# A change to a kernel

A Trainium2 kernel in Tile. Each change is traced through the code before it is run; then its result is given, and at the end why.

## The inputs

From the reference program:

~~~python
D_MODEL = 2048
BATCH = 1
SEQ = 256
DEPTH = 1
FOX_HEADS = 8
FOX_HEAD_DIM = 128
FOX_WIDTH = FOX_HEADS * FOX_HEAD_DIM
NSA_HEADS = 8
NSA_KV_GROUPS = 2
NSA_HPG = NSA_HEADS // NSA_KV_GROUPS
NSA_QK_DIM = 192
NSA_V_DIM = 128
NSA_WIDTH = NSA_HEADS * NSA_V_DIM
CMP_BLOCK = 32
CMP_STRIDE = 16
CMP_HIDDEN = 256
SEL_BLOCK = 64
SEL_TOPK = 16
SEL_LOCAL = 2
FORCE_SCORE = 1.0e4
WINDOW = 512
Q_BLOCK = 128
SEL_Q_CHUNK = 32
KV_K = NSA_KV_GROUPS * NSA_QK_DIM
KV_V = NSA_KV_GROUPS * NSA_V_DIM
D_FF = -(-(8 * D_MODEL) // (3 * 256)) * 256
RMS_EPS = 1e-6
IN_SPLITS = (FOX_WIDTH, FOX_WIDTH, FOX_WIDTH, FOX_HEADS,
             NSA_HEADS * NSA_QK_DIM, KV_K, KV_V, KV_K, KV_V, KV_K, KV_V,
             3 * NSA_HEADS, D_MODEL, D_MODEL)
D_IN = sum(IN_SPLITS)
kernel_name = "hybrid_fox_nsa_gated_parallel_block"
_drawn_inputs = setup_inputs
def setup_inputs(seed: int = 0) -> dict:
    key = jax.random.key(seed)
    ks = jax.random.split(key, 24)
    f32 = jnp.float32
    L = DEPTH
    def nrm(k, shape, fan_in):
        return jax.random.normal(k, shape, f32) * fan_in ** -0.5
    def gain(k, shape):
        return 1.0 + 0.02 * jax.random.normal(k, shape, f32)
    return {
        "x": jax.random.normal(ks[0], (BATCH, SEQ, D_MODEL), f32),
        "norm_attn": gain(ks[1], (L, D_MODEL)),
        "w_in": nrm(ks[2], (L, D_MODEL, D_IN), D_MODEL),
        "fox_f_bias": 3.0 + 0.1 * jax.random.normal(ks[3], (L, FOX_HEADS), f32),
        "fox_q_gain": gain(ks[4], (L, FOX_HEAD_DIM)),
        "fox_k_gain": gain(ks[5], (L, FOX_HEAD_DIM)),
        "nsa_q_gain": gain(ks[6], (L, NSA_QK_DIM)),
        "nsa_kc_gain": gain(ks[7], (L, NSA_QK_DIM)),
        "nsa_ks_gain": gain(ks[8], (L, NSA_QK_DIM)),
        "nsa_kw_gain": gain(ks[9], (L, NSA_QK_DIM)),
        "cmp_pe_k": 0.02 * jax.random.normal(ks[10], (L, CMP_BLOCK, NSA_QK_DIM), f32),
        "cmp_w1_k": nrm(ks[11], (L, CMP_BLOCK * NSA_QK_DIM, CMP_HIDDEN), CMP_BLOCK * NSA_QK_DIM),
        "cmp_w2_k": nrm(ks[12], (L, CMP_HIDDEN, NSA_QK_DIM), CMP_HIDDEN),
        "cmp_pe_v": 0.02 * jax.random.normal(ks[13], (L, CMP_BLOCK, NSA_V_DIM), f32),
        "cmp_w1_v": nrm(ks[14], (L, CMP_BLOCK * NSA_V_DIM, CMP_HIDDEN), CMP_BLOCK * NSA_V_DIM),
        "cmp_w2_v": nrm(ks[15], (L, CMP_HIDDEN, NSA_V_DIM), CMP_HIDDEN),
        "w_up_fox": nrm(ks[16], (L, FOX_WIDTH, D_MODEL), FOX_WIDTH),
        "w_up_nsa": nrm(ks[17], (L, NSA_WIDTH, D_MODEL), NSA_WIDTH),
        "w_out": nrm(ks[18], (L, D_MODEL, D_MODEL), D_MODEL),
        "norm_ffn": gain(ks[19], (L, D_MODEL)),
        "w_ffn_gate": nrm(ks[20], (L, D_MODEL, D_FF), D_MODEL),
        "w_ffn_up": nrm(ks[21], (L, D_MODEL, D_FF), D_MODEL),
        "w_ffn_down": nrm(ks[22], (L, D_FF, D_MODEL), D_FF),
    }
def setup_inputs(seed=0):
    import zlib
    import numpy as np
    out = dict(_drawn_inputs(seed))
    spreads = {}
    factors = {'norm_attn': 6.419,
     'fox_f_bias': 4.567,
     'fox_q_gain': 8.0,
     'fox_k_gain': 8.0,
     'nsa_q_gain': 8.0,
     'nsa_kc_gain': 8.0,
     'nsa_ks_gain': 8.0,
     'nsa_kw_gain': 8.0,
     'cmp_pe_k': 8.0,
     'cmp_pe_v': 43.274,
     'norm_ffn': 4.047}
    for name, (base, spread) in spreads.items():
        noise = np.random.default_rng([zlib.crc32(name.encode()), seed]).standard_normal(out[name].shape)
        drawn = base * np.exp(spread * noise) if base else spread * noise
        out[name] = __import__('jax').numpy.asarray(drawn.astype(out[name].dtype))
    for name, factor in factors.items():
        out[name] = (out[name] * factor).astype(out[name].dtype)
    return out
~~~

## The kernel

This version passes the check below. Parts that the changes do not touch are left out, as marked.

~~~python
from contextlib import ExitStack
import concourse.bass as bass
import concourse.tile as tile
from concourse import mybir
from concourse.masks import make_identity
from concourse._compat import with_exitstack
F32 = mybir.dt.float32
F32R = mybir.dt.float32r
AF = mybir.ActivationFunctionType
ALU = mybir.AluOpType
AX = mybir.AxisListType
P = 128
D = 2048
KB = D // P
T = 256
NT = T // P
# ... lines 17 to 19 left out
FH, FD = 8, 128
NH, DK, DV = 8, 192, 128
# ... lines 22 to 25 left out
RAW_BUFS, SPLIT_BUFS = 5, 4
LOAD_AHEAD, SPLIT_AHEAD = 8, 3
class Chunk:
    def __init__(self, src, nkb, n, mm, pre=None, done=None, need=None):
        self.src, self.nkb, self.n, self.mm = src, nkb, n, mm
        self.pre, self.done, self.need = pre, done, need
        self.raw = self.hi = self.lo = None
class Task:
    def __init__(self, gen):
        self.gen, self.wait, self.over = gen, 0, False
    def step(self):
        try:
            self.wait = next(self.gen) or 1
# ... lines 39 to 41 left out
def hybrid_block(ctx: ExitStack, tc: tile.TileContext, x, norm_attn, w_in, fox_f_bias,
# ... lines 43 to 46 left out
    (x, norm_attn, w_in, fox_f_bias, fox_q_gain, fox_k_gain, nsa_q_gain, nsa_kc_gain,
     nsa_ks_gain, nsa_kw_gain, cmp_pe_k, cmp_w1_k, cmp_w2_k, cmp_pe_v, cmp_w1_v, cmp_w2_v,
     w_up_fox, w_up_nsa, w_out, norm_ffn, w_ffn_gate, w_ffn_up, w_ffn_down, out) = (
        a[0] for a in (
            x, norm_attn, w_in, fox_f_bias, fox_q_gain, fox_k_gain, nsa_q_gain, nsa_kc_gain,
# ... lines 52 to 61 stand in the diff
    uid = [0]
# ... lines 63 to 76 stand in the diff
    vec = work.tile([46, P], F32, tag="pt", name="vec", bufs=2)
    nc.vector.memset(vec, 0.0)
    pek = work.tile([16, 384], F32, tag="p3", name="pek", bufs=2)
    pev = work.tile([32, P], F32, tag="p3", name="pev", bufs=2)
    fbias = const.tile([P, FH], F32, name="fbias")
    def load_vectors():
# ... lines 83 to 86 left out
        for j, g in enumerate((nsa_q_gain, nsa_kc_gain, nsa_ks_gain, nsa_kw_gain)):
            nc.sync.dma_start(vec[34 + j:35 + j, :], row(g[0:P]))
            for o in (0, DK - P):
                nc.sync.dma_start(vec[38 + j:39 + j, o:o + DK - P], row(g[P:DK]))
        nc.sync.dma_start(pek, cmp_pe_k.rearrange("(j i) d -> j (i d)", i=2))
        nc.sync.dma_start(pev, cmp_pe_v)
# ... lines 93 to 99 stand in the diff
    def spawn(gen):
        tk = Task(gen)
        tasks.append(tk)
        return tk
# ... lines 104 to 108 left out
    def slot():
        left = 2
        for tk in list(tasks):
            if tk.over:
                continue
            tk.wait -= 1
            if tk.wait <= 0 and left:
                tk.step()
                left -= 1
        tasks[:] = [tk for tk in tasks if not tk.over]
    def load(ch):
        ch.raw = wpool.tile([P, 1024], F32, tag="raw", name=nm("raw"), bufs=RAW_BUFS)
        eng = nc.scalar if ch is stream[0] else nc.sync
# ... lines 122 to 128 stand in the diff
        hi = wpool.tile([P, 1024], F32R, tag="hi", name=nm("hi"), bufs=SPLIT_BUFS)
        lo = wpool.tile([P, 1024], F32R, tag="lo", name=nm("lo"), bufs=SPLIT_BUFS)
        nc.scalar.activation(hi[:, :m], ch.raw[:, :m], AF.Copy)
        nc.vector.tensor_tensor(lo[:, :m], ch.raw[:, :m], hi[:, :m].bitcast(F32), op=ALU.subtract)
        ch.hi = hi[:, :m].rearrange("p (k n) -> p k n", k=ch.nkb)
        ch.lo = lo[:, :m].rearrange("p (k n) -> p k n", k=ch.nkb)
    def gemm(src, c0, n, nkb, stat, done, need=None, sizes=None):
        accs = []
        res = []
        kb1 = 0
        for w in sizes or [2] * (nkb // 2):
            kb0, kb1 = kb1, kb1 + w
            first, last = kb0 == 0, kb1 == nkb
            def pre(first=first):
                if first:
                    accs.extend(bank("acc") for _ in range(NT))
            def mm(ch, kb0=kb0, w=w, first=first, last=last):
                def one(t, j):
                    kb = kb0 + j
                    h, l = stat(kb, t, 0), stat(kb, t, 1)
                    o = accs[t][:, :n]
                    nc.tensor.matmul(o, h, ch.hi[:, j], start=first and j == 0, stop=False)
                    nc.tensor.matmul(o, h, ch.lo[:, j], start=False, stop=False)
                    nc.tensor.matmul(o, l, ch.hi[:, j], start=False, stop=last and j == w - 1)
                if last:
                    for t in range(NT):
                        for j in range(w):
                            one(t, j)
                else:
                    for j in range(w):
                        for t in range(NT):
                            one(t, j)
            fin = (lambda: done(accs)) if last else None
# ... lines 162 to 178 stand in the diff
            d = base[:, o:o + n]
            nc.gpsimd.iota(d, pattern=[[st_, n]], base=b, channel_multiplier=-1,
                           allow_small_or_imprecise_dtypes=True)
# ... lines 182 to 194 left out
    tp = bank("tp")
    for _ in range(12):
        nc.tensor.transpose(tp[:, 0:P], ident, ident)
    tp = bank("tp")
    nc.tensor.transpose(tp[:, 0:16], vna, ident[:16, :16])
    nc.vector.tensor_copy(vecT[:, 0:16], tp[:, 0:16])
    def vectors():
        tp = bank("tp")
# ... lines 203 to 207 left out
    def stat_of(tiles):
        return lambda kb, t, part: tiles[kb // 4][:, part, kb % 4, t * P:(t + 1) * P]
    def transpose_gain(dst, srcs, q, gcol):
        for k in range(4):
            b = bank("tp")[:, :T]
            c = q * 512 + k * P
            for t in range(NT):
                nc.tensor.transpose(b[:, t * P:(t + 1) * P], srcs[t][:, c:c + P], ident)
            g = vecT[:, gcol + q * 4 + k:gcol + q * 4 + k + 1]
            nc.scalar.activation(dst[:, 0, k], b, AF.Copy, scale=g)
            nc.vector.scalar_tensor_tensor(dst[:, 1, k], b, g, dst[:, 0, k].bitcast(F32),
                                           op0=ALU.mult, op1=ALU.subtract)
    def transpose_plain(dst, srcs):
        for t in range(NT):
            b = bank("tp")
            for j in range(4):
                nc.tensor.transpose(b[:, j * P:(j + 1) * P], srcs[t][:, j * P:(j + 1) * P], ident)
            b3 = b.rearrange("p (k c) -> p k c", k=4)
            hi = dst[:, 0, :, t * P:(t + 1) * P]
            nc.scalar.activation(hi, b3, AF.Copy)
            nc.vector.tensor_tensor(dst[:, 1, :, t * P:(t + 1) * P], b3, hi.bitcast(F32), op=ALU.subtract)
# ... lines 229 to 243 stand in the diff
                if t:
                    row_ssq(ss[:, 4 + q:5 + q], xs)
                else:
                    junk = wk([P, 512], "qs", 4)
                    nc.vector.tensor_tensor_reduce(out=junk, in0=xs, in1=xs, scale=1.0, scalar=0.0, op0=ALU.mult,
# ... lines 249 to 255 stand in the diff
        vectors()
        yield 3
        constants()
    spawn(x_norm())
# ... lines 260 to 276 stand in the diff
            nc.vector.tensor_scalar(cf[:, sl], r[:, sl], rx[:, t:t + 1], float(scale), op0=ALU.mult, op1=ALU.mult)
            q = wk([P, 512], "qs", 4)
            src = accs[t][:, c0:c0 + nh * dk].rearrange("p (h d) -> p h d", h=nh)
            q3 = q.rearrange("p (h d) -> p h d", d=P if dk == P else 2 * P)[:, :nh]
            nc.vector.tensor_tensor(q3[:, :, 0:dk], src, cf[:, sl].unsqueeze(2).to_broadcast([P, nh, dk]), op=ALU.mult)
# ... lines 282 to 288 left out
    def fox_qk(accs, dst, h0, scale, gcol):
        qs = yield from head_norm(accs, 0, 4, FD, scale)
# ... lines 291 to 308 left out
        nc.scalar.activation(da, a, AF.Copy, scale=vecT[:, VNA:VNA + 1])
        nc.scalar.activation(db, b, AF.Copy, scale=g)
# ... lines 311 to 314 left out
        ah, al, bh, bl = (k[:, groups, c:c + n] for k in (kah, kal, kbh, kbl[0:64]))
        nc.scalar.activation(ah, a, AF.Copy, scale=ga_)
        nc.scalar.activation(bh, b, AF.Copy, scale=gb_)
        nc.vector.scalar_tensor_tensor(al, a, ga_, ah.bitcast(F32), op0=ALU.mult, op1=ALU.subtract)
        nc.vector.scalar_tensor_tensor(bl, b[0:64], gb_[0:64], bh[0:64].bitcast(F32),
                                       op0=ALU.mult, op1=ALU.subtract)
    def nsa_qk(accs, c0, nh, scale, store):
        qs = yield from head_norm(accs, c0, nh, DK, scale)
# ... lines 323 to 339 left out
    vsw = const.tile([P, NT, 2, 2, DV], F32, name="vsw")
    vhl = const.tile([P, 2, 2, 2, DV], F32R, name="vhl")
    def v_split(j):
# ... lines 343 to 349 stand in the diff
            ext = tok[:, t, 640:896].rearrange("p (g d) -> p g d", g=2)
            put("v", ext[:, :, 0:64], g3[:, :, P:DK], t)
            put("v", ext[:, :, 64:P], g3[:, :, 0:64], t)
        st["xa", 0] = spawn(build_xa_k())
    def kv2(accs):
        tok = st["tok"]
# ... lines 356 to 375 left out
        nc.scalar.activation(e, e, AF.Exp, scale=-1.0)
# ... lines 377 to 387 left out
    def tok_transpose(y):
        tok, tT = st["tok"], st["tT"]
        b = bank("tp")
        for g in range(2):
            for t in range(NT):
                c = (g * DK, 640 + g * P, g * DK + 64, 384 + g * P)[y]
                nc.tensor.transpose(b[:, (g * 2 + t) * P:(g * 2 + t + 1) * P], tok[:, t, c:c + P], ident)
# ... lines 395 to 401 stand in the diff
        xa = st["xa_t"]
        for a in range(2):
            raw = wk([P, 8, 3, 30], "p3", 2)
            for g in range(2):
                for y, lo, hi, par in ((0, 0, P, 0), (1, 0, 64, 0), (1, 64, P, 1), (2, 0, P, 1)):
                    src = tT[lo:hi, y, g].rearrange("p (n j i) -> p j n i", j=8, i=2)[:, :, a:a + 15, par]
                    pe = vecT[lo:hi, VPK + 16 * y + 8 * a:VPK + 16 * y + 8 * a + 8]
# ... lines 409 to 415 stand in the diff
            xa[a] = xt
            yield 1
    def build_xa_v():
        yield 1
# ... lines 420 to 426 stand in the diff
                src = tT[:, 3, g].rearrange("p (n i) -> p i n", i=16)[:, :, a:a + 15]
                pe = vecT[:, VPV + 16 * a:VPV + 16 * a + 16]
                nc.vector.tensor_tensor(raw[:, :, g * 15:(g + 1) * 15], src,
                                        pe.unsqueeze(2).to_broadcast([P, 16, 15]), op=ALU.add)
            sl = slice(16 * a, 16 * a + 16)
# ... lines 432 to 436 left out
    def cmp_chunks():
        res = []
        for which, w1, nkb in ((0, cmp_w1_k, 48), (1, cmp_w1_v, 32)):
            for kb0 in range(0, nkb, 4):
                def mm(ch, which=which, kb0=kb0):
                    xt = st["xa_t"][2] if which else st["xa_t"][kb0 // 24]
# ... lines 443 to 451 left out
                last = kb0 + 4 == nkb
                fin = (lambda which=which: st.__setitem__(("cmp", which), spawn(cmp_finish(which)))) if last else None
# ... lines 454 to 461 left out
    def cmp_finish(which):
# ... lines 463 to 466 left out
        hs = wk([P, 2, 60], "qs", 4)
        nc.scalar.activation(hs.rearrange("p c n -> p (c n)"), b[:, 0:120], AF.Copy)
        pre = wk([P, 2, 30], "cs", 4)
        nc.vector.tensor_tensor(pre, hs[:, :, 0:30], hs[:, :, 30:60], op=ALU.add)
        e = wk([P, 2, 30], "cs", 4)
        nc.scalar.activation(e, pre, AF.Exp, scale=-1.0)
# ... lines 473 to 475 left out
        hid = wk([P, 2, 30], "cs", 4)
        nc.vector.tensor_tensor(hid, pre, rc, op=ALU.mult)
        w2 = cmp_w2_v if which else cmp_w2_k
        nd = DV if which else DK
# ... lines 480 to 482 left out
        if which:
# ... lines 484 to 489 left out
            nc.scalar.activation(vcg[:NCB, 0], b3, AF.Copy)
            nc.vector.tensor_tensor(vcg[:NCB, 1], b3, vcg[:NCB, 0].bitcast(F32), op=ALU.subtract)
            return
# ... lines 493 to 499 stand in the diff
        nc.scalar.activation(junk[:30, :DK], kn[:30, :DK], AF.Square, accum_out=ss[:30, 0:1])
        nc.vector.tensor_scalar(ss[:30, 1:2], ss[:30, 0:1], 1.0 / DK, EPS, op0=ALU.mult, op1=ALU.add)
        nc.gpsimd.tensor_tensor(ss[:30, 2:3], ss[:30, 1:2], nhalf[:30, 0:1], op=ALU.pow)
        nc.vector.tensor_scalar(kn[:30, :DK], kn[:30, :DK], ss[:30, 2:3], None, op0=ALU.mult)
# ... lines 504 to 510 left out
    def fox_decay(srcs):
# ... lines 512 to 517 left out
        nc.scalar.activation(u, az, AF.Exp, scale=-1.0)
# ... lines 519 to 524 left out
        s2 = wk([P, NT, FH], "fd", 8)
        nc.vector.tensor_tensor(s2, s, s, op=ALU.mult)
# ... lines 527 to 544 left out
        nct = wk([FH, T], "qs", 4)
        nc.vector.tensor_scalar(nct, b[:FH, 0:T], -1.0, None, op0=ALU.mult)
        nc.vector.tensor_copy(cq.rearrange("p t h -> p (t h)"), b[:, 256:272])
        yield 1
# ... lines 549 to 555 stand in the diff
        mx = wk([P, 6], "mx", 4)
        sm = wk([P, 6], "mx", 4)
        for j, (s, b, o) in enumerate(parts):
            nc.vector.tensor_tensor_reduce(out=o, in0=s, in1=b, scale=-1.0, scalar=3.0e38, op0=ALU.add,
# ... lines 560 to 564 left out
        if coef is not None:
            nc.vector.tensor_tensor(rc[:, :n], rc[:, :n], coef, op=ALU.mult)
        for j, (s, b, o) in enumerate(parts):
            nc.vector.tensor_scalar(o, o, rc[:, j:j + 1], None, op0=ALU.mult)
    def put_oT(dst, h, o):
        nc.scalar.activation(dst[0][:, h], o[:, :T], AF.Copy)
# ... lines 571 to 577 stand in the diff
            if h >= 0:
                o = bank("O")
                nc.tensor.matmul(o[:, 0:T], v[:, 0, h * FD:(h + 1) * FD], pt[h][:, 0:T], start=True, stop=False)
                nc.tensor.matmul(o[:, P:T], v[:, 1, h * FD:(h + 1) * FD], pt[h][:, T:384], start=False, stop=True)
                put_oT(oT, h, o)
# ... lines 583 to 590 left out
            if h < FH:
# ... lines 592 to 598 left out
                nc.tensor.matmul(sc[:, P:384], qT[:, h, P:T], kT[:, h, 0:T], start=True, stop=True)
                pb[h] = wk([P, 768], "p3", 2)
                softmax_parts([(sc[:, P:384], bf[:, P:384], pb[h][:, P:384]),
                               (sc[:, 0:P], bf[:, 0:P], pb[h][:, 0:P])], None)
# ... lines 603 to 609 stand in the diff
            nc.scalar.activation(q[:, 0], qa[:, h], AF.Copy)
            nc.vector.tensor_tensor(q[:, 1], qa[:, h], q[:, 0].bitcast(F32), op=ALU.subtract)
        q_split(0)
        yield 1
        for s in range(NH + 2):
# ... lines 615 to 677 left out
                               (sc[0][:, 256:271], bf[:, 527:542], p[:, 784:799])], gsw[:, h])
            yield 1 if s else 3
# ... lines 680 to 700 stand in the diff
                accs, c0, 2, DK ** -0.5, lambda t, a, b: put_q(h0, a, b, t))))
        return done
    sx = stat_of(xT)
    def proj(c0, n, done, **kw):
        return gemm(w_in, c0, n, KB, sx, done, **kw)
    stream = []
    stream += proj(OFF_KC, 512, kv1, sizes=[1, 1] + [2] * 7) + proj(OFF_KC + 512, 512, kv2)
    mid = []
# ... lines 709 to 716 left out
    def start_fox(fv_done):
        def done(accs):
            fv_done(accs)
            for tk in st["qk"] + [st["decay"]]:
                finish(tk)
            st["fox"] = spawn(fox_attention())
# ... lines 723 to 726 left out
    for i, ch in enumerate(mid):
        while cmps and i > first + (len(mid) - 1 - first) * (20 - len(cmps)) / 20:
            stream.append(cmps.pop(0))
        stream.append(ch)
    assert not cmps
    stream += tail
    ga = []
# ... lines 734 to 742 stand in the diff
            if i == 3:
                for t in range(NT):
                    nc.scalar.activation(ga[t], ga[t], AF.Sigmoid)
        return done
    for i in range(4):
        stream += proj(OFF_GA + 512 * i, 512, ga_evac(i))
    def up_a_evac(i):
        def done(accs):
            sl = slice(i * 512, (i + 1) * 512)
            for t in range(NT):
                nc.vector.tensor_tensor(ga[t][:, sl], accs[t], ga[t][:, sl], op=ALU.mult)
# ... lines 754 to 758 left out
    mT = [None] * 4
    mtask = {}
    def gb_evac(i):
        def done(accs):
            st["gb"] = []
            for t in range(NT):
                g = wk([P, 512], "qs", 4)
                nc.scalar.activation(g, accs[t], AF.Sigmoid, scale=rx[:, t:t + 1])
                st["gb"].append(g)
# ... lines 768 to 774 stand in the diff
            ms = []
            for t in range(NT):
                m = st["gb"][t]
                nc.vector.tensor_tensor(m, accs[t], m, op=ALU.mult)
                nc.vector.tensor_tensor(m, m, ga[t][:, i * 512:(i + 1) * 512], op=ALU.add)
                ms.append(m)
            mtask[i] = spawn(merge(i, st["gb"], ms))
        return done
    for i in range(4):
# ... lines 784 to 813 stand in the diff
        return done
# ... lines 815 to 870 stand in the diff
                    continue
                break
            if nload < 8 and nload % 2 == 0:
                load_x(nload // 2)
            load(stream[nload])
            nload += 1
            if nload == 9:
# ... lines 878 to 883 stand in the diff
        if ch.pre:
            ch.pre()
        ch.mm(ch)
        if i in (0, 2, 4):
# ... lines 888 to 893 stand in the diff
    while tasks:
        slot()
_INS = ["x", "norm_attn", "w_in", "fox_f_bias", "fox_q_gain", "fox_k_gain", "nsa_q_gain", "nsa_kc_gain",
        "nsa_ks_gain", "nsa_kw_gain", "cmp_pe_k", "cmp_w1_k", "cmp_w2_k", "cmp_pe_v", "cmp_w1_v",
        "cmp_w2_v", "w_up_fox", "w_up_nsa", "w_out", "norm_ffn", "w_ffn_gate", "w_ffn_up", "w_ffn_down"]
_OUTS = [((1, 256, 2048), "float32")]
def kernel(**inputs):
# ... lines 901 to 907 left out
    for name in _INS:
        a = _np.ascontiguousarray(inputs[name])
        arrays[f"in_{name}_dram"] = a
        args.append(nc.dram_tensor(f"in_{name}_dram", a.shape, _mybir.dt.from_np(a.dtype), kind="ExternalInput").ap())
    for i, (shape, dtype) in enumerate(_OUTS):
        dt = _mybir.dt.from_np(_np.dtype(dtype))
        args.append(nc.dram_tensor(f"out_{i}_dram", shape, dt, kind="ExternalOutput").ap())
# ... lines 915 to 919 left out
~~~

## The check

Each version is built for the chip and then run in the instruction-level simulator with its race detector on. The run must end, and the outputs must be finite and agree with the reference within bounds. A version can fail by a data race, a semaphore race, a deadlock, NaN or inf, wrong values, a read of memory that it has not written, or a refusal by the build. The simulator fills memory that was never written with NaN and refuses most reads of bytes that still belong to an earlier tile. Tile gives a tile its slot at its first write; tiles of one tag take their slots in the order in which the code first writes them, while other ready work may be reordered; a deadlock over slots is found when the kernel is built.

## Change 1, to the kernel above

~~~diff
--- before.py
+++ after.py
@@ -52,10 +52,15 @@
             nsa_ks_gain, nsa_kw_gain, cmp_pe_k, cmp_w1_k, cmp_w2_k, cmp_pe_v, cmp_w1_v,
             cmp_w2_v, w_up_fox, w_up_nsa, w_out, norm_ffn, w_ffn_gate, w_ffn_up,
             w_ffn_down, out))
-    const = ctx.enter_context(tc.tile_pool(name="const", bufs=1))
-    wpool = ctx.enter_context(tc.tile_pool(name="wpool", bufs=1))
-    big = ctx.enter_context(tc.tile_pool(name="big", bufs=12))
-    work = ctx.enter_context(tc.tile_pool(name="work", bufs=1))
+    keep = ctx.enter_context(tc.tile_pool(name="keep", bufs=1))
+    left = ctx.enter_context(ExitStack())
+    right = ctx.enter_context(ExitStack())
+    ypool = right.enter_context(tc.tile_pool(name="ypool", bufs=4, side="right"))
+    wpool = right.enter_context(tc.tile_pool(name="wpool", bufs=1, side="right"))
+    const = left.enter_context(tc.tile_pool(name="const", bufs=1))
+    mpool = left.enter_context(tc.tile_pool(name="mpool", bufs=4))
+    xpool = left.enter_context(tc.tile_pool(name="xpool", bufs=4))
+    work = left.enter_context(tc.tile_pool(name="work", bufs=1))
     dram = ctx.enter_context(tc.tile_pool(name="dram", bufs=1, space=bass.MemoryType.DRAM))
     psum = ctx.enter_context(tc.tile_pool(name="psum", bufs=1, space=bass.MemoryType.PSUM))
     ctx.enter_context(tc.manual_schedule())
@@ -63,14 +68,15 @@
     def nm(s):
         uid[0] += 1
         return f"{s}_{uid[0]}"
-    def u8(shape, dt=F32):
-        return big.tile(shape, dt, tag="u8", name=nm("u8"), bufs=12)
+    def u8(pool, shape, dt=F32):
+        return pool.tile(shape, dt, tag="u8", name=nm("u8"), bufs=4)
     def wk(shape, tag, bufs, dt=F32):
-        return work.tile(shape, dt, tag=tag, name=nm(tag), bufs=bufs)
+        pool = keep if tag in ("qs", "sm") else work
+        return pool.tile(shape, dt, tag=tag, name=nm(tag), bufs=bufs)
     def bank(tag):
         tag = "acc" if tag == "acc" else "m"
         return psum.tile([P, 512], F32, tag=tag, name=nm(tag), bufs=4)
-    xin = [u8([P, D]) for _ in range(NT)]
+    xin = [u8(mpool, [P, D]) for _ in range(NT)]
     def load_x(q):
         for t in range(NT):
             nc.sync.dma_start(xin[t][:, q * 512:(q + 1) * 512], x[t * P:(t + 1) * P, q * 512:(q + 1) * 512])
@@ -93,7 +99,7 @@
         nc.sync.dma_start(fbias, fox_f_bias.partition_broadcast(P))
     vna = work.tile([16, P], F32, tag="pt", name="vna", bufs=2)
     nc.scalar.dma_start(vna, norm_attn.rearrange("(k p) -> k p", p=P))
-    ident = const.tile([P, P], F32, name="ident")
+    ident = keep.tile([P, P], F32, name="ident")
     make_identity(nc, ident)
     chunks = []
     tasks = []
@@ -122,7 +128,7 @@
         eng.dma_start(ch.raw[:, :ch.nkb * ch.n].rearrange("p (k n) -> p k n", k=ch.nkb),
                       ch.src.rearrange("(k p) n -> p k n", p=P))
         if ch is stream[0]:
-            warm = wk([P, 16], "sm", 12)
+            warm = wk([P, 16], "sm", 11)
             nc.scalar.activation(warm[:, 0:1], ident[:, 0:1], AF.Exp)
     def split(ch):
         m = ch.nkb * ch.n
@@ -162,17 +168,17 @@
             nd = (lambda kb0=kb0: need(kb0)) if need else None
             res.append(Chunk(src[kb0 * P:kb1 * P, c0:c0 + n], w, n, mm, pre, fin, nd))
         return res
-    vecT = const.tile([P, 46 + 48 + 32], F32, name="vecT")
+    vecT = keep.tile([P, 46 + 48 + 32], F32, name="vecT")
     VA, VF, VQ, VK, VNA, VNB, VPK, VPV = 0, 16, 32, 33, 34, 38, 46, 94
     base = const.tile([P, 542], F32, name="base")
     maskF = const.tile([P, 384], F32, name="maskF")
     cvalid = const.tile([P, NH], F32, name="cvalid")
     tri = const.tile([P, 256], F32, name="tri")
     slope = [2.0 ** -(h + 1) for h in range(NH)]
-    nhalf = const.tile([P, 16], F32, name="nhalf")
+    nhalf = keep.tile([P, 16], F32, name="nhalf")
     nc.gpsimd.memset(nhalf, -0.5)
-    rx = const.tile([P, NT], F32, name="rx")
-    rh = const.tile([P, NT], F32, name="rh")
+    rx = keep.tile([P, NT], F32, name="rx")
+    rh = keep.tile([P, NT], F32, name="rh")
     def constants():
         for o, n, b, st_ in ((0, P, 0, 1), (P, T, -P, 1), (384, P, 0, 1), (512, NCB, CBLK - 1, STRIDE),
                              (527, NCB, CBLK - 1 - P, STRIDE)):
@@ -229,15 +235,15 @@
             yield 1
     def rstd_from(dst, ssq, n):
         w = ssq.shape[-1]
-        v = wk([P, 16], "sm", 12)
+        v = wk([P, 16], "sm", 11)
         nc.vector.tensor_scalar(v[:, :w], ssq, 1.0 / n, EPS, op0=ALU.mult, op1=ALU.add)
         nc.gpsimd.tensor_tensor(dst, v[:, :w], nhalf[:, :w], op=ALU.pow)
     def row_ssq(dst, src):
         junk = wk([P, 512], "qs", 4)
         nc.scalar.activation(junk[:, :src.shape[-1]], src, AF.Square, accum_out=dst)
-    xT = [u8([P, 2, 4, T], F32R) for _ in range(4)]
+    xT = [u8(xpool, [P, 2, 4, T], F32R) for _ in range(4)]
     def x_norm():
-        ss = wk([P, 16], "sm", 12)
+        ss = wk([P, 16], "sm", 11)
         for q in range(4):
             for t in range(NT):
                 xs = xin[t][:, q * 512:(q + 1) * 512]
@@ -249,7 +255,7 @@
                                                    op1=ALU.add, accum_out=ss[:, q:q + 1])
             if q < 3:
                 yield 1 if q == 0 else 2
-        s2 = wk([P, 16], "sm", 12)
+        s2 = wk([P, 16], "sm", 11)
         nc.vector.tensor_reduce(s2[:, :NT], ss[:, :8].rearrange("p (t q) -> p t q", t=NT), axis=AX.X, op=ALU.add)
         rstd_from(rx, s2[:, :NT], D)
         yield 1
@@ -260,17 +266,17 @@
     st = {"xa_t": [None] * 3}
     def head_norm(accs, c0, nh, dk, scale):
         n = NT * nh
-        ss = wk([P, 16], "sm", 12)
+        ss = wk([P, 16], "sm", 11)
         for t in range(NT):
             for j in range(nh):
                 junk = wk([P, 512], "qs", 4)
                 nc.scalar.activation(junk[:, :dk], accs[t][:, c0 + j * dk:c0 + (j + 1) * dk], AF.Square,
                                      scale=rx[:, t:t + 1], accum_out=ss[:, t * nh + j:t * nh + j + 1])
         yield 1
-        r = wk([P, 16], "sm", 12)
+        r = wk([P, 16], "sm", 11)
         rstd_from(r[:, :n], ss[:, :n], dk)
         yield 1
-        cf = wk([P, 16], "sm", 12)
+        cf = wk([P, 16], "sm", 11)
         qs = []
         for t in range(NT):
             sl = slice(t * nh, (t + 1) * nh)
@@ -343,7 +349,7 @@
         nc.scalar.activation(vhl[:, 0, j], vsw[:, 0, j], AF.Copy)
         nc.vector.tensor_tensor(vhl[:, 1, j], vsw[:, 0, j], vhl[:, 0, j].bitcast(F32), op=ALU.subtract)
     def kv1(accs):
-        tok = st["tok"] = u8([P, NT, 1024])
+        tok = st["tok"] = u8(mpool, [P, NT, 1024])
         for t in range(NT):
             put("a", tok[:, t, 0:512], accs[t], t)
             g3 = accs[t][:, 0:384].rearrange("p (g d) -> p g d", g=2)
@@ -395,7 +401,7 @@
         nc.vector.tensor_copy(tT[:, y].rearrange("p g t -> p (g t)"), b)
     def build_xa_k():
         yield 1
-        tT = st["tT"] = u8([P, 4, 2, T])
+        tT = st["tT"] = u8(mpool, [P, 4, 2, T])
         for y in range(3):
             tok_transpose(y)
             yield 1
@@ -409,7 +415,7 @@
                     nc.vector.tensor_tensor(raw[lo:hi, :, y, g * 15:(g + 1) * 15], src,
                                             pe.unsqueeze(2).to_broadcast([hi - lo, 8, 15]), op=ALU.add)
             yield 1
-            xt = u8([P, 24, 60], F32R)
+            xt = u8(ypool, [P, 24, 60], F32R)
             r2 = raw.rearrange("p j y n -> p (j y) n")
             nc.scalar.activation(xt[:, :, 0:30], r2, AF.Copy)
             nc.vector.tensor_tensor(xt[:, :, 30:60], r2, xt[:, :, 0:30].bitcast(F32), op=ALU.subtract)
@@ -420,7 +426,7 @@
         tT = st["tT"]
         tok_transpose(3)
         yield 1
-        xt = u8([P, 32, 60], F32R)
+        xt = u8(ypool, [P, 32, 60], F32R)
         for a in range(2):
             raw = wk([P, 16, 30], "p3", 2)
             for g in range(2):
@@ -493,7 +499,7 @@
         b = bank("tp")
         for c in range(2):
             nc.tensor.matmul(b[:30, :DK], hid[:, c], wt[:, c], start=c == 0, stop=c == 1)
-        ss = wk([P, 16], "sm", 12)
+        ss = wk([P, 16], "sm", 11)
         kn = wk([P, 512], "qs", 4)
         nc.vector.tensor_copy(kn[:30, :DK], b[:30, :DK])
         junk = wk([P, 512], "qs", 4)
@@ -549,7 +555,7 @@
         cd = dram.tile([FH, T], F32, name="cd")
         nc.gpsimd.dma_start(cd, nct)
         yield 2
-        st["cbc"] = u8([P, FH, T])
+        st["cbc"] = u8(mpool, [P, FH, T])
         nc.gpsimd.dma_start(st["cbc"], cd.partition_broadcast(P))
     def softmax_parts(parts, coef):
         n = len(parts)
@@ -571,7 +577,7 @@
         nc.vector.tensor_tensor(dst[1][:, h], o[:, :T], dst[0][:, h].bitcast(F32), op=ALU.subtract)
     def fox_attention():
         qT, kT, v, cbc = st["fqT"], st["fkT"], st["fv"], st["cbc"]
-        oT = st["oTf"] = [u8([P, FH, T], F32R) for _ in range(2)]
+        oT = st["oTf"] = [u8(ypool, [P, FH, T], F32R) for _ in range(2)]
         pb, pt = {}, {}
         for s in range(FH + 2):
             h = s - 2
@@ -603,7 +609,7 @@
             yield 3
     def nsa_attention():
         qa, qb = st["nqa"], st["nqb"]
-        oT = st["oTn"] = [u8([P, NH, T], F32R) for _ in range(2)]
+        oT = st["oTn"] = [u8(mpool, [P, NH, T], F32R) for _ in range(2)]
         pb, pt, qsp = {}, {}, {}
         def q_split(h):
             q = qsp[h] = wk([P, 2, T], "qs", 4, F32R)
@@ -680,21 +686,21 @@
     def fox_evac(key, gcol, h0, scale):
         def done(accs):
             if key not in st:
-                st[key] = u8([P, FH, T])
+                st[key] = u8(mpool, [P, FH, T])
             st.setdefault("qk", []).append(spawn(fox_qk(accs, st[key], h0, scale, gcol)))
         return done
     def fv_evac(c0):
         def done(accs):
             if "fv" not in st:
-                st["fv"] = u8([P, NT, 1024])
+                st["fv"] = u8(mpool, [P, NT, 1024])
             for t in range(NT):
                 put("av"[t], st["fv"][:, t, c0:c0 + 512], accs[t], t)
         return done
     def nq_evac(h0, c0):
         def done(accs):
             if "nqa" not in st:
-                st["nqa"] = u8([P, NH, T])
-                st["nqb"] = u8([P, NH, T], F32R)
+                st["nqa"] = u8(ypool, [P, NH, T])
+                st["nqb"] = u8(ypool, [P, NH, T], F32R)
             if c0:
                 st["decay"] = spawn(fox_decay([accs[t][:, 0:8] for t in range(NT)]))
             st.setdefault("nq", []).append(spawn(nsa_qk(
@@ -734,9 +740,9 @@
     def ga_evac(i):
         def done(accs):
             if i == 0:
-                ga.extend(u8([P, D]) for _ in range(NT))
                 for tk in st["nq"] + [st["gate"], st["cmp", 0], st["cmp", 1], st["fox"]]:
                     finish(tk)
+                ga.extend(u8(mpool, [P, D]) for _ in range(NT))
                 st["nsa"] = spawn(nsa_attention())
             for t in range(NT):
                 put("av"[t], ga[t][:, i * 512:(i + 1) * 512], accs[t], t)
@@ -768,7 +774,7 @@
         return done
     def merge(i, gb, ms):
         yield 1
-        mT[i] = u8([P, 2, 4, T], F32R)
+        mT[i] = u8(ypool, [P, 2, 4, T], F32R)
         yield from transpose_plain(mT[i], ms)
     def up_b_evac(i):
         def done(accs):
@@ -784,30 +790,83 @@
         stream += proj(OFF_GB + 512 * i, 512, gb_evac(i))
         stream += gemm(w_up_nsa, i * 512, 512, 8, stat_o("oTn"), up_b_evac(i),
                        need=lambda kb0: [st["nsa"]])
-    hs = []
-    hT = [None] * 4
+    pools = {}
+    n_att = len(stream)
+    def open2():
+        left.close()
+        pools[2] = left.enter_context(tc.tile_pool(name="pool2", bufs=1, reuse_waits="tile"))
+    def open3():
+        right.close()
+        pools[3] = right.enter_context(tc.tile_pool(name="pool3", bufs=1, side="right", reuse_waits="tile"))
+    def p2(shape, tag, bufs, dt=F32):
+        return pools[2].tile(shape, dt, tag=tag, name=nm(tag), bufs=bufs)
+    def p3(shape, tag, bufs, dt=F32):
+        return pools[3].tile(shape, dt, tag=tag, name=nm(tag), bufs=bufs)
+    hacc = dram.tile([T, D], F32, name="hacc")
+    hss = keep.tile([P, NT, 4], F32, name="hss")
+    SH = (0, 2, 4)
+    def put_plain(dst, b, gains):
+        for k in range(2):
+            hi, lo, src = dst[:, 0, k], dst[:, 1, k], b[:, k * T:(k + 1) * T]
+            if gains is None:
+                continue
+            nc.scalar.activation(hi, src, AF.Copy, scale=gains[k])
+            nc.vector.scalar_tensor_tensor(lo, src, gains[k], hi.bitcast(F32), op0=ALU.mult, op1=ALU.subtract)
+        if gains is None:
+            d0, d1 = (dst[:, o].rearrange("p k t -> p (k t)") for o in range(2))
+            nc.scalar.activation(d0, b, AF.Copy)
+            nc.vector.tensor_tensor(d1, b, d0.bitcast(F32), op=ALU.subtract)
+    def put_seven(dst, b, gains):
+        f = p2([P, 8, P], "F", 1)
+        f2 = f.rearrange("p o t -> p (o t)")
+        if gains is None:
+            nc.scalar.activation(f2[:, 0:512], b, AF.Copy)
+        else:
+            for k in range(2):
+                nc.scalar.activation(f2[:, k * T:(k + 1) * T], b[:, k * T:(k + 1) * T], AF.Copy, scale=gains[k])
+        nc.vector.tensor_tensor(f[:, 4], f[:, 3], f[:, 0], op=ALU.subtract)
+        nc.vector.tensor_tensor(f[:, 5], f[:, 1], f[:, 0], op=ALU.subtract)
+        nc.vector.scalar_tensor_tensor(f[:, 6], f[:, 4], -1.0, f[:, 1], op0=ALU.mult, op1=ALU.subtract)
+        nc.vector.tensor_tensor(f[:, 7], f[:, 2], f[:, 6], op=ALU.add)
+        d0, d1 = (dst[:, o].rearrange("p o t -> p (o t)") for o in range(2))
+        src = f2[:, (8 - dst.shape[2]) * P:8 * P]
+        nc.scalar.activation(d0, src, AF.Copy)
+        nc.vector.tensor_tensor(d1, src, d0.bitcast(F32), op=ALU.subtract)
+    def transpose_pair(make, srcs, c, seven, gains=None):
+        b = bank("tp")
+        for k in range(2):
+            for o, t in enumerate((1, 0) if seven and k == 0 else (0, 1)):
+                nc.tensor.transpose(b[:, (2 * k + o) * P:(2 * k + o + 1) * P],
+                                    srcs[t][:, c + k * P:c + (k + 1) * P], ident)
+        dst = make(seven)
+        (put_seven if seven else put_plain)(dst, b, gains)
+        return dst
+    hT = [None] * 8
     htask = {}
-    hss = const.tile([P, NT, 4], F32, name="hss")
     xre = {}
+    def make_h(seven):
+        return p2([P, 2, 8, P], "h7", len(SH), F32R) if seven else p2([P, 2, 2, T], "hp", 8 - len(SH), F32R)
     def load_xre(i):
-        xre[i] = [wk([P, 512], "qs", 4) for _ in range(NT)]
+        xre[i] = [p2([P, 512], "q2", 5) for _ in range(NT)]
         for t in range(NT):
             nc.gpsimd.dma_start(xre[i][t], x[t * P:(t + 1) * P, i * 512:(i + 1) * 512])
     def h_tail(i):
         yield 1
-        hT[i] = u8([P, 2, 4, T], F32R)
-        transpose_gain(hT[i], hs, i, VF)
+        for a in range(2):
+            kp = 2 * i + a
+            gains = [vecT[:, VF + 2 * kp + k:VF + 2 * kp + k + 1] for k in range(2)]
+            hT[kp] = transpose_pair(make_h, xre[i], a * 256, kp in SH, gains)
+            yield 1
     def out_evac(i):
         def done(accs):
-            if i == 0:
-                hs.extend(u8([P, D]) for _ in range(NT))
-            sl = slice(i * 512, (i + 1) * 512)
             load_xre(i)
             for t in range(NT):
-                nc.vector.tensor_tensor(hs[t][:, sl], accs[t], xre[i][t], op=ALU.add)
-                row_ssq(hss[:, t, i:i + 1], hs[t][:, sl])
+                h = xre[i][t]
+                nc.vector.tensor_tensor(h, accs[t], h, op=ALU.add)
+                row_ssq(hss[:, t, i:i + 1], h)
+                nc.sync.dma_start(hacc[t * P:(t + 1) * P, i * 512:(i + 1) * 512], h)
             if i == 3:
-                s2 = wk([P, 16], "sm", 12)
+                s2 = wk([P, 16], "sm", 11)
                 nc.vector.tensor_reduce(s2[:, :NT], hss, axis=AX.X, op=ALU.add)
                 rstd_from(rh, s2[:, :NT], D)
             htask[i] = spawn(h_tail(i))
@@ -815,56 +874,199 @@
     for i in range(4):
         stream += gemm(w_out, i * 512, 512, KB, stat_of(mT), out_evac(i),
                        need=lambda kb0: [mtask[kb0 // 4]])
-    hid = [None] * 11
-    ftask = {}
-    def gate_evac(f):
-        def done(accs):
-            st["fg"] = []
+    PARTS = 4
+    class Pair:
+        def __init__(self, unit, kp, seven, srcs, mm, pre=None, mid=None, done=None, need=None):
+            self.unit, self.kp, self.seven, self.srcs, self.mm = unit, kp, seven, srcs, mm
+            self.pre, self.mid, self.done, self.need = pre, mid, done, need
+            self.parts = 2 if seven else 1
+            self.raw = None
+            self.op = []
+        def load(self):
+            self.raw = p2([P, 4, 512], "raw8", 3)
+            for src, dst in zip(self.srcs, (self.raw[:, 1:3], self.raw[:, 0:4:3])):
+                nc.sync.dma_start(dst, src.rearrange("(k p) n -> p k n", p=P))
+        def split(self, n):
+            mk = (p2, p2, p3, p3)[n % PARTS]
+            hi, lo = (mk([P, 4, 512], k, 2, F32R) for k in ("hi8", "lo8"))
+            src, m = self.raw, 4
+            if self.seven:
+                if not self.op:
+                    w = self.raw
+                    s = self.sums = p3([P, 4, 512], "sums", 1)
+                    nc.vector.tensor_tensor(s[:, 0:2], w[:, 0].unsqueeze(1).to_broadcast([P, 2, 512]), w[:, 1:4:2],
+                                            op=ALU.add)
+                    nc.vector.tensor_tensor(s[:, 2], s[:, 0], w[:, 3], op=ALU.add)
+                    nc.vector.tensor_tensor(s[:, 3], s[:, 2], w[:, 2], op=ALU.add)
+                    src, m = w[:, 1:4], 3
+                else:
+                    src = self.sums
+            h, l = hi[:, :m], lo[:, :m]
+            nc.scalar.activation(h, src, AF.Copy)
+            nc.vector.tensor_tensor(l, src, h.bitcast(F32), op=ALU.subtract)
+            self.op.append((hi, lo))
+        def free(self):
+            self.raw = self.sums = None
+            self.op = []
+    def unit(order, sevens, srcs, act, done, need, hooks=None, add=None):
+        hooks = hooks or {}
+        ns = sum(kp in sevens for kp in order)
+        plain = {(0, 0): "m2", (0, 1): "m3", (1, 0): "m4", (1, 1): "c"} if ns else {
+            (t, c): ("c", t, c) for t in range(NT) for c in range(2)}
+        total, seen, bk = {}, {}, {}
+        for kp in order:
+            for k in [f"m{j}" for j in range(1, 8)] if kp in sevens else list(plain.values()) * 2:
+                total[k] = total.get(k, 0) + 1
+        def mac(key, h, l, hi, lo):
+            if key not in bk:
+                bk[key] = bank("acc" if key in ("m1", "m5", "m6", "m7") or isinstance(key, tuple) else "tp")
+            o, n = bk[key], seen.get(key, 0)
+            seen[key] = n + 1
+            nc.tensor.matmul(o, h, hi, start=n == 0, stop=False)
+            nc.tensor.matmul(o, h, lo, start=False, stop=False)
+            nc.tensor.matmul(o, l, hi, start=False, stop=n + 1 == total[key])
+        def mm_seven(ch):
+            a = act(ch.kp)
+            o0 = a.shape[2] - 7
+            for key, o, part, slot_ in (("m1", 0, 0, 0), ("m5", 3, 1, 0), ("m7", 4, 1, 1), ("m6", 5, 1, 2),
+                                        ("m2", 1, 0, 1), ("m4", 2, 1, 3), ("m3", 6, 0, 2)):
+                hi, lo = ch.op[part]
+                mac(key, a[:, 0, o0 + o], a[:, 1, o0 + o], hi[:, slot_], lo[:, slot_])
+        def mm_plain(ch):
+            a = act(ch.kp)
+            hi, lo = ch.op[0]
+            for c in range(2):
+                if c and ch.mid:
+                    ch.mid()
+                for t in range(NT):
+                    for k in range(2):
+                        sl = ((1, 2), (0, 3))[c][k]
+                        if a.shape[2] == 8:
+                            ah, al = (a[:, o, ((1, 2), (0, 3))[t][k]] for o in range(2))
+                        else:
+                            ah, al = (a[:, o, k, t * P:(t + 1) * P] for o in range(2))
+                        mac(plain[t, c], ah, al, hi[:, sl], lo[:, sl])
+        sb = {}
+        def half(tag_pool, bufs):
+            return p2([P, 512], "q2", 5) if tag_pool == 2 else wk([P, 512], "qs", 4)
+        def combine():
+            t1, u, t3, w = half(1, 4), half(2, 6), half(1, 4), half(2, 6)
+            tt = nc.vector.tensor_tensor
+            nc.scalar.activation(t1, bk["m1"], AF.Copy)
+            tt(u, bk["m6"], t1, op=ALU.add)
+            tt(t3, bk["m7"], u, op=ALU.add)
+            tt(w, bk["m5"], t3, op=ALU.add)
+            tt(u, bk["m5"], u, op=ALU.add)
+            if add is not None:
+                d = add()
+                tt(t1, t1, d[0, 0], op=ALU.add)
+                tt(t3, t3, d[1, 0], op=ALU.add)
+                tt(u, u, d[0, 1], op=ALU.subtract)
+                tt(w, w, d[1, 1], op=ALU.subtract)
+            for k in ("m1", "m5", "m6", "m7"):
+                del bk[k]
+            sb.update({(0, 0): t1, (0, 1): u, (1, 0): t3, (1, 1): w})
+        def last():
+            if not ns:
+                done({k: bk[plain[k]] for k in plain}, True)
+            else:
+                for k in ((0, 0), (1, 0), (0, 1), (1, 1)):
+                    t = sb[k]
+                    nc.vector.tensor_tensor(t, bk[plain[k]], t, op=ALU.subtract if k[1] else ALU.add)
+                done(sb, False)
+            bk.clear()
+        last7 = max((j for j, kp in enumerate(order) if kp in sevens), default=-1)
+        for j, kp in enumerate(order):
+            def fin(j=j):
+                if j == last7:
+                    combine()
+                if j == len(order) - 1:
+                    last()
+            sv = kp in sevens
+            pre, mid = hooks.get((j, 0)), hooks.get((j, 1))
+            stream.append(Pair(unit, kp, sv, srcs(kp), mm_seven if sv else mm_plain, pre, mid, fin,
+                               (lambda kp=kp: need(kp)) if need else None))
+    hid = {}
+    hsrc = {}
+    GROUPS = ((0, 4), (4, 8), (8, 11))
+    SD = {8: (0, 2, 4), 6: (0, 2)}
+    def make_hid(seven):
+        return p3([P, 2, 7, P], "i7", 3, F32R) if seven else p3([P, 2, 2, T], "ip", 5, F32R)
+    def hid_pair(f, a, g):
+        f0, f1 = GROUPS[g]
+        hid[f, a] = transpose_pair(make_hid, hsrc[f], a * 256, (f - f0) * 2 + a in SD[2 * (f1 - f0)])
+    def swiglu(f):
+        def done(c, in_psum):
+            g = {}
             for t in range(NT):
-                g = wk([P, 512], "qs", 4)
-                nc.scalar.activation(g, accs[t], AF.Silu, scale=rh[:, t:t + 1])
-                st["fg"].append(g)
+                g[t] = wk([P, 512], "qs", 4) if in_psum else c[t, 0]
+                nc.scalar.activation(g[t], c[t, 0], AF.Silu, scale=rh[:, t:t + 1])
+            hsrc[f] = []
+            for t in range(NT):
+                o = p2([P, 512], "q2", 5) if in_psum else c[t, 1]
+                nc.vector.scalar_tensor_tensor(o, c[t, 1], rh[:, t:t + 1], g[t], op0=ALU.mult, op1=ALU.mult)
+                hsrc[f].append(o)
         return done
-    def hid_tail(f, gs):
-        yield 1
-        hid[f] = u8([P, 2, 4, T], F32R)
-        yield from transpose_plain(hid[f], gs)
-    def up_evac(f):
-        def done(accs):
-            gs = st["fg"]
+    def two(w, r0, c0):
+        return lambda kp: [w[r0 + kp * 2 * P:r0 + (kp + 1) * 2 * P, c:c + 512] for c in (c0, c0 + 512)]
+    def down(g, i):
+        pre = {}
+        final = g == len(GROUPS) - 1
+        cols = lambda c: slice((2 * i + c) * 512, (2 * i + c + 1) * 512)
+        def fetch():
             for t in range(NT):
-                nc.vector.scalar_tensor_tensor(gs[t], accs[t], rh[:, t:t + 1], gs[t], op0=ALU.mult, op1=ALU.mult)
-            ftask[f] = spawn(hid_tail(f, gs))
-        return done
-    def down_evac(i, final):
-        def done(accs):
-            sl = slice(i * 512, (i + 1) * 512)
-            for t in range(NT):
-                nc.vector.tensor_tensor(hs[t][:, sl], accs[t], hs[t][:, sl], op=ALU.add)
+                for c in range(2):
+                    pre[t, c] = p2([P, 512], "q2", 5) if c else wk([P, 512], "qs", 4)
+                    nc.gpsimd.dma_start(pre[t, c], hacc[t * P:(t + 1) * P, cols(c)])
+        def done(c, in_psum):
+            for t, h in ((0, 0), (1, 0), (0, 1), (1, 1)):
+                rows = slice(t * P, (t + 1) * P)
                 if final:
-                    nc.sync.dma_start(out[t * P:(t + 1) * P, sl], hs[t][:, sl])
-        return done
-    sh = stat_of(hT)
-    for f0, f1 in ((0, 6), (6, 11)):
+                    nc.sync.dma_start(out[rows, cols(h)], c[t, h])
+                else:
+                    nc.gpsimd.dma_start(hacc[rows, cols(h)], c[t, h], accum_op=ALU.add)
+        return fetch, done, (lambda: pre) if final else None
+    pend = []
+    for g, (f0, f1) in enumerate(GROUPS):
         for f in range(f0, f1):
-            nd = lambda kb0: [htask[kb0 // 4]]
-            stream += gemm(w_ffn_gate, f * 512, 512, KB, sh, gate_evac(f), need=nd)
-            stream += gemm(w_ffn_up, f * 512, 512, KB, sh, up_evac(f), need=nd)
-        for i in range(4):
-            stream += gemm(w_ffn_down[f0 * 512:f1 * 512, :], i * 512, 512, (f1 - f0) * 4,
-                           lambda kb, t, part, f0=f0: hid[f0 + kb // 4][:, part, kb % 4, t * P:(t + 1) * P],
-                           down_evac(i, f1 == 11), need=lambda kb0, f0=f0: [ftask[f0 + kb0 // 4]])
+            sevens = SH if f else ()
+            order = [0, 2, 1, 3, 4, 5, 6, 7] if f else list(range(8))
+            hooks = {}
+            if pend:
+                q = pend.pop()
+                hooks = {(2, 0): lambda q=q: hid_pair(q, 0, g_of[q]), (2, 1): lambda q=q: hid_pair(q, 1, g_of[q])}
+            unit(order, sevens, lambda kp, f=f: [w[kp * 2 * P:(kp + 1) * 2 * P, f * 512:(f + 1) * 512]
+                                                 for w in (w_ffn_gate, w_ffn_up)],
+                 lambda kp: hT[kp], swiglu(f), lambda kp: [htask[kp // 2]], hooks)
+            pend.append(f)
+        n = 2 * (f1 - f0)
+        order = [0, 2, 1] + list(range(3, n)) if n == 8 else list(range(n))
+        for i in range(2):
+            fetch, done, add = down(g, i)
+            hooks = {}
+            if pend:
+                q = pend.pop()
+                hooks = {(order.index(1), o): lambda q=q, o=o: hid_pair(q, o, g_of[q]) for o in range(2)}
+            if add:
+                hooks[0, 0] = fetch
+            unit(order, SD[n], two(w_ffn_down, f0 * 512, i * 1024),
+                 lambda kp, f0=f0: hid[f0 + kp // 2, kp % 2], done, None, hooks, add)
+    g_of = {f: g for g, (f0, f1) in enumerate(GROUPS) for f in range(f0, f1)}
     nload = nsplit = 0
+    ffn = next(j for j, ch in enumerate(stream) if isinstance(ch, Pair))
     def split_ahead(i):
-        return min(i + min(SPLIT_AHEAD, 2 + i // 4), len(stream) - 1)
+        return min(i + min(SPLIT_AHEAD, 2 + i // 4), ffn - 1)
     def split_next():
         nonlocal nsplit
         split(stream[nsplit])
         nsplit += 1
         if nsplit == 1:
             transpose_gain(xT[0], xin, 0, VA)
-    for i, ch in enumerate(stream):
-        while nload < min(i + LOAD_AHEAD, len(stream)):
+    def run_att(i, ch):
+        nonlocal nload
+        if i == n_att:
+            open2()
+        while nload < min(i + LOAD_AHEAD, ffn):
             if nload - nsplit >= RAW_BUFS:
                 if nsplit <= split_ahead(i):
                     split_next()
@@ -878,6 +1080,35 @@
                 load_vectors()
         while nsplit <= split_ahead(i):
             split_next()
+    parts = [(j, o) for j in range(ffn, len(stream)) for o in range(stream[j].parts)]
+    npart = 0
+    pload = ffn
+    def run_ffn(i):
+        nonlocal npart, pload
+        if i == ffn:
+            open3()
+        while True:
+            moved = False
+            split_upto = parts[npart - 1][0] if npart else ffn - 1
+            raw_out = pload - 1 - split_upto
+            if pload < len(stream) and raw_out < 3 and (i >= ffn or i + 8 >= ffn):
+                stream[pload].load()
+                pload += 1
+                moved = True
+            elif npart < len(parts):
+                j, o = parts[npart]
+                out_parts = sum(1 for (q, _) in parts[:npart] if q >= i)
+                if j < pload and out_parts < (PARTS if i >= ffn else 2) and (i >= ffn or i + 3 >= ffn):
+                    stream[j].split(npart)
+                    npart += 1
+                    moved = True
+            if not moved:
+                break
+    for i, ch in enumerate(stream):
+        if i < ffn:
+            run_att(i, ch)
+        if i + 8 >= ffn:
+            run_ffn(i)
         if ch.need:
             for tk in ch.need():
                 finish(tk)
@@ -888,6 +1119,11 @@
             transpose_gain(xT[i // 2 + 1], xin, i // 2 + 1, VA)
         if ch.done:
             ch.done()
+        if i >= ffn:
+            ch.free()
+            slot()
+            slot()
+            continue
         ch.raw = ch.hi = ch.lo = None
         if ch.nkb < 4:
             slot()
~~~

### Trace

1. Hunks in order.
- Pools: `keep` (left, stays), `ypool`/`wpool` (right), `const`/`mpool`/`xpool`/`work` (left).
- `u8` takes a pool of 4 slots; `qs`/`sm` move to `keep`; `sm` 12 to 11.
- `ident`, `vecT`, `nhalf`, `rx`, `rh`, `hss` go to `keep`.
- xT to `xpool`; xin, tok, tT, cbc, fq, fk, fv, oTn, ga to `mpool`; xa, nqa, nqb, oTf, mT to `ypool`.
- `ga_evac` finishes tasks before creating ga.
- New `open2`/`open3`, DRAM tile `hacc`, seven-product pairs, `Pair`, `unit`, `down`, drivers `run_att`/`run_ffn`.

2. Space before the first close: 12 u8 slots become 4+4+4 of 8192 B, the same bytes; `sm` shrinks by 64 B. Growth is negligible.

3. Space after `open2`, with the right side still holding ypool and wpool.
- pool2: q2 5·2048=10240, h7 3·8192=24576, hp 5·4096=20480, raw8 3·8192=24576, hi8+lo8 4·8192=32768, F 4096. Sum 116736.
- Right: 4·8192 + 13·4096 = 86016.
- keep: 8192+704+512+504+64+8+8+32=10024, about 10080 with 32 B rounding.
- Total 212832 against 224−16, about 208 KiB, from the Trainium skill's SBUF page. It fits with next to nothing to spare, on the printed tiles. Whether a left-out line adds a wpool tag is not visible.
- After `open3`: 32768+8192+21504+20480=82944, below 86016.

4. Do closed pools have late users? `open2` runs at `i == n_att`. What can remain is merge(3): mT[3] from ypool, ms in `qs`, ident in keep. Later `wk` calls use only qs and sm. p2 is first used after n_att (w_out has 32 chunks, run_ffn starts 8 before ffn). `open3` follows the last w_out matmul; h_tail(3) uses p2, vecT and ident. The early splits n=0,1 pick p2 by `(p2, p2, p3, p3)[n % PARTS]`, and f=0 has no sevens, so p3 `sums` is not touched early. No closed-pool user is printed.

5. mpool: xin, xin, tok, tT fill 4; fq, fk, fv, cbc then need them back; ga ×2 and oTn ×2 need those back. The moved `finish(... st["fox"])` precedes both. ypool: xa ×3 plus nqa is 4; nqb needs xa[0] read; oTf ×2 needs all xa read. The order of nq, cmp and fv chunks in `mid`/`tail` is left out, so no cycle can be shown. mT ×4 replaces nqa, nqb and oTf after nsa and up_fox.

6. Is the algebra right? With `(1, 0)` order at k=0, f0=A21, f1=A11, f2=A12, f3=A22; f4=A22−A21, f5=A11−A21, f6=A21−A22−A11, f7=A12+f6. Raw: 1=B11, 2=B21, 0=B12, 3=B22; sums s0=B11+B12, s1=B12+B22, s2=B11+B12+B22, s3=s2+B21.
- C11=m1+m2: A11B11+A12B21.
- C21=m4+m7+m6+m1: A22B21+(A21−A11)B11+A11B11, correct.
- C12=m3−(m5+m6+m1): m5+m6+m1 = −A11B12+(A21−A22−A11)B22; the difference is A11B12+A12B22, correct.
- C22=c−w: w=−A22B22−A21B12, correct.
The `add` tiles are subtracted for column 1, which `op=ALU.subtract` later negates, so hacc enters positively.

7. Layout: `o0 = a.shape[2] - 7` gives f[1+o] for both 8 and 7 block forms. f=0 reads hT[0], [2], [4] in plain form: `((1, 2), (0, 3))[t][k]` picks A11, A12, A21, A22. Gains: kp covers vecT columns VF+2kp+k, matching `a * 256`.

8. PSUM: a mixed unit holds m1, m5, m6, m7 in the four "acc" banks and m2, m4, m3, c in the four "m" banks. The transposes of `hid_pair` need an "m" bank too. Does that lock up? Hooks sit at position 2, after sevens 0 and 2 opened only m2, m4, m3; hook (2,0) uses the fourth bank, c=0 touches m2/m4, the mid hook uses the fourth again, then "c" opens. For n=6 the hook position is 1, after one seven: same state. f=0 uses four acc banks, leaving "m" for h_tail. Each key has its own bank, `start=n == 0` occurs once per bank, and the count in `total` matches (m2: 3+5·2=13). Two groups never share a zero region.

9. Split slots: `out_parts < PARTS` limits live parts to four consecutive, so two per pool against 2 buffers. Part n reuses part n−4, whose pair is below i. `raw_out < 3` allows three unsplit raws. A seven's second part reads only `sums`, written at the first part; the next seven rewrites it after both splits. First trip (i=ffn−8) loads 3 raws; at ffn−3 two parts are split; once pload=len, the splits that are left continue through the `elif`.

10. q2 (5): xre uses 2 per i, freed by h_tail. In mixed units hsrc holds 2 until position 2; combine comes at j=4 and takes 2. Final down i=0: fetch takes 2 beside hsrc's 2, giving 4; hsrc is read by position 1, combine at position 2 takes 2, giving 4. qs: pre 2 plus t1, t3 is 4 of 4. At down i=1, fetch waits only for reads or output DMAs already issued. hid: groups of 8 need i7 3 and ip 5, exactly the buffers; the next group's first pair follows both down units.

11. Operands: `combine` and `last` give VectorE one PSUM input each; `swiglu` in f=0 pairs PSUM with SBUF g. The accumulating DMA is issued from gpsimd, the only legal generator. The Trainium skill's DMA page warns that an accumulate beside another access of the same bytes loses writes unless the earlier semaphore is waited for. hacc is a Tile DRAM tile, so the sync write, both accumulates and the fetch are tracked accesses and each is ordered behind the former.

12. Names: `g_of` is defined before any hook runs; `left` inside `slot` is a local; `fetch` fills `pre` before `add()` reads it at combine. hid for the last f is made at position 2 (or 1), before pairs 6, 7 (or 4, 5).

13. Numbers: the seven products add a few roundings on hi/lo operands with about fp32 accuracy, so an error of concern is unlikely.

14. Weighing: no fault was found in the printed lines. Remaining risks are the very thin SBUF margin, the unseen chunk order for ypool, and the ordering of pool2 memory over closed pools. The riskiest access is the accumulate into `hacc`, closed by its being a tracked tile in `nc.gpsimd.dma_start(hacc[...], c[t, h], accum_op=ALU.add)`. The forecast is a pass.

Verdict before the run: it passes the check (chance of passing: 77 in 100).

### Result

The version passed the check. It also gave the right result on a Trainium2 chip.

## Why change 1 passed

A near version deadlocked:

~~~text
DeadlockException: Deadlock detected!
Tile qs_2130_11592 (needed by I-11593, InstDMACopy from kernel.py::1020) is waiting for a slot of tag 'qs' of pool 'keep' (bufs=4); all of that tag's slots are held by qs_2086_11343, qs_2088_11347, qs_2103_11414, qs_2105_11416.
Tile q2_2106_11417 (needed by I-11421, InstTensorTensor from kernel.py::958) is waiting for a slot of tag 'q2' of pool 'pool2' (bufs=5); all of that tag's slots are held by q2_2068_11218, q2_2070_11220, q2_2087_11345, q2_2089_11349, q2_2104_11415.
[cut]
~~~

From that version to this one:

~~~diff
--- before.py
+++ after.py
@@ -1041,5 +1041,5 @@
             pend.append(f)
         n = 2 * (f1 - f0)
-        order = [0, 2, 1] + list(range(3, n))
+        order = [0, 2, 1] + list(range(3, n)) if n == 8 else list(range(n))
         for i in range(2):
             fetch, done, add = down(g, i)
@@ -1047,5 +1047,5 @@
             if pend:
                 q = pend.pop()
-                hooks = {(2, 0): lambda q=q: hid_pair(q, 0, g_of[q]), (2, 1): lambda q=q: hid_pair(q, 1, g_of[q])}
+                hooks = {(order.index(1), o): lambda q=q, o=o: hid_pair(q, o, g_of[q]) for o in range(2)}
             if add:
                 hooks[0, 0] = fetch
~~~

The tightest place is the last `down` group, where `n` is 6, `SD[6]` is `(0, 2)`, and `fetch` already holds two of the five `q2` slots. The last `hsrc` holds two more until both `hid_pair` calls have read it.

In this version `order` is `list(range(n))`, so seven 2 stands at position 2 and `combine()` runs there. `order.index(1)` puts both hooks at position 1. `hsrc` is released first, so `u` and `w` bring the count to 2 + 2 = 4 of 5.

The near version used `[0, 2, 1]` there, so `combine()` ran after position 1 and the hooks came at position 2. That needs 2 + 2 + 2 = 6 slots. The message shows it: q2_2106_11417 waits for an `InstTensorTensor` while five `q2` tiles are held. By order of names these are likely `hsrc` (2068, 2070), `pre` (2087, 2089) and `u` (2104); the waiting tile is likely `w`.

The release likely could not overtake it: pair 4 is plain, and `put_plain` reads its bank with a VectorE subtract that is queued behind the blocked write. The waiting `qs` tile belongs to an `InstDMACopy`, likely the next `fetch`.

The rule, from the message and code: a tile's last readers must not stand behind a write that waits for its slot. Groups with `n == 8` have no `fetch`, and combine at position 4.

The trace in hindsight. The forecast was right. Step 10 decided it: it counted `hsrc` read by position 1, `combine` at position 2 and 4 of 5 `q2` slots, which is the count the near version breaks. The recounts agree: 212832 bytes against about 208 KiB, 13 accumulations for m2, 32 `w_out` chunks, and the block algebra of step 6. Step 5 rested on the left-out order of chunks in `mid` and `tail`; step 3 on no further `wpool` tag; step 11 on Tile tracking `hacc`. The passing build settles the slot and space doubts. The check's race detector and the separate right result on a chip support the `hacc` ordering, and step 13's estimate of the error is borne out by the check.

To carry over. When a reordered loop moves the point where new tiles are taken, count the tag's slots at that point for each group size, including prefetched tiles and older tiles whose last readers come later in the code.
